# A change to a kernel

A Trainium2 kernel in Tile for eight cores. Each change is traced through the code before it is run; then its result is given, and at the end why.

## The inputs

From the reference program:

~~~python
D_MODEL = 1024
BATCH = 1
SEQ = 512
DEPTH = 1
GDN_HEADS = 4
GDN_HEAD_DIM = 128
GDN_WIDTH = GDN_HEADS * GDN_HEAD_DIM
CONV_WIDTH = 4
GDN_CHUNK = 64
DSA_HEADS = 4
DSA_HEAD_DIM = 128
DSA_WIDTH = DSA_HEADS * DSA_HEAD_DIM
Q_RANK = 256
KV_RANK = 256
IDX_HEADS = 16
IDX_DIM = 64
IDX_TOPK_MAX = 256
Q_BLOCK = 128
REL_BUCKETS = 32
REL_MAX_DIST = 1024
PEER_HEADS = 8
PEER_KEYS = 128
PEER_EXPERTS = PEER_KEYS * PEER_KEYS
PEER_KEY_DIM = 256
PEER_TOPK = 16
PEER_BLOCK = 128
MIX_WIDTH = GDN_WIDTH + DSA_WIDTH
IN_SPLIT_SIZES = (GDN_WIDTH, GDN_WIDTH, GDN_WIDTH, GDN_WIDTH, GDN_HEADS, GDN_HEADS,
                  Q_RANK, KV_RANK, IDX_DIM, IDX_HEADS)
IN_WIDTH = sum(IN_SPLIT_SIZES)
EPS = 1e-6
F32 = jnp.float32
kernel_name = "hybrid_gdn_dsa_peer_block"
~~~

## The kernel

This version passes the check below. Parts that the changes do not touch are left out, as marked.

~~~python
import math
import numpy as np
import ml_dtypes
import concourse.bass as bass
from contextlib import ExitStack
from concourse import mybir
F32 = mybir.dt.float32
BF16 = mybir.dt.bfloat16
U32 = mybir.dt.uint32
AF = mybir.ActivationFunctionType
OP = mybir.AluOpType
AX = mybir.AxisListType
RG = [list(range(8))]
NEG = -1.0e30
EPS = 1e-6
LNEXP = "natural_log_exp_and_others"
REGIONS = [(0, 1, 0, 16), (1, 1, 16, 8), (2, 2, 24, 5), (4, 4, 34, 3), (8, 8, 46, 1)]
NCAND = 54
# ... lines 19 to 21 left out
def _bf(a):
    return np.ascontiguousarray(np.asarray(a, np.float32).astype(ml_dtypes.bfloat16))
# ... lines 24 to 30 left out
def _const_tables():
    i = np.arange(128)
    r, c = i[:, None], i[None, :]
    ident = (r == c).astype(np.float32)
# ... lines 35 to 38 left out
    for L in (8, 16, 32, 64):
# ... lines 40 to 46 left out
    cf = {"identf": ident, "triu": (r <= c).astype(np.float32), "onesf": np.ones((128, 128))}
# ... lines 48 to 50 left out
    code = np.zeros(NCAND, np.uint32)
# ... lines 52 to 55 left out
    cu = np.concatenate([np.arange(128, dtype=np.uint32), code])
    cu = np.ascontiguousarray(np.broadcast_to(cu[None], (128, 128 + NCAND)))
# ... lines 58 to 62 left out
def _bucket_onehot():
# ... lines 64 to 74 left out
    return _bf(e)
def kernel(tc, ins, outs):
    nc = tc.nc
    V, S, G, T, Q = nc.vector, nc.scalar, nc.gpsimd, nc.tensor, nc.sync
    pid = nc.sync.partition_id()
    hd = nc.s_assert_within(pid >> 1, 0, 3)
    pidg = nc.gpsimd.partition_id()
    hdg = nc.s_assert_within(pidg >> 1, 0, 3)
    cbn, OB, cfn, OF, cun, cmn = _const_tables()
    cb_d = nc.inline_tensor(cbn, name="cst_b")
    cf_d = nc.inline_tensor(cfn, name="cst_f")
# ... lines 86 to 91 stand in the diff
        P0 = top.enter_context(tc.sbuf_pool(name="persist", bufs=1))
        PSG = top.enter_context(tc.psum_pool(name="psg", bufs=3))
        PSD = top.enter_context(tc.psum_pool(name="psd", bufs=3))
        PU = top.enter_context(tc.psum_pool(name="pu", bufs=2))
        def pg_(shape, dt=F32):
            return PSG.tile(shape, dt, name="psg", tag="psg")
        def pd_(shape, dt=F32):
            return PSD.tile(shape, dt, name="psd", tag="psd")
        def sb(pool, shape, dt, name):
            return pool.tile(shape, dt, name=name)
        cb = sb(P0, list(cbn.shape), BF16, "cb")
        cf = sb(P0, list(cfn.shape), F32, "cf")
        cu = sb(P0, list(cun.shape), U32, "cu")
        def CB(k):
            o, w = OB[k]
            return cb[:, o:o + w]
        def CF(k):
            o, w = OF[k]
            return cf[:, o:o + w]
# ... lines 111 to 114 left out
        S.preload_act_table_set(LNEXP)
        PE_ = top.enter_context(tc.sbuf_pool(name="early", bufs=1))
        wd = PE_.tile([128, 8, 600], BF16, name="wd", offset=0)
        wqi = PE_.tile([128, 2, 1024], BF16, name="wqi", offset=9600)
        wqd = PE_.tile([128, 2, 16, 2, 64], BF16, name="wqd", offset=13696)
        wg = PE_.tile([128, 8, 384], BF16, name="wg", offset=21888)
        hx = PE_.tile([128, 8, 8, 64], BF16, name="hx", offset=28032)
        wq = PE_.tile([128, 8, 2048], BF16, name="wq", offset=0)
        vexp = PE_.tile([128, 16, 1024], BF16, name="vexp", offset=0)
        kT = sb(P0, [128, 16, 128], BF16, "kT")
# ... lines 125 to 132 stand in the diff
        PRL = MS.enter_context(tc.sbuf_pool(name="stream", bufs=3))
        PD2 = MS.enter_context(tc.sbuf_pool(name="d2", bufs=8))
        PG1 = MS.enter_context(tc.sbuf_pool(name="g1", bufs=16))
        def m(shape, dt, name):
            return sb(PM, shape, dt, name)
        def d2(shape, dt, name):
# ... lines 139 to 208 stand in the diff
        r1b = m([128, 64], F32, "r1b")
        rsq(r1b[:], pr1[:], 1024.0)
# ... lines 211 to 286 stand in the diff
        cqT = m([128, 2, 64], F32, "cqT")
        for b in range(2):
            V.scalar_tensor_tensor(cqT[:, b, :], pcv2[:, b, :], gq[:, b:b + 1], crs[:, 0, :], OP.mult, OP.mult)
        cqh = m([128, 2, 64], BF16, "cqh")
# ... lines 291 to 311 stand in the diff
        V.memset(pvz[:, 0:3], 0.0)
        zr = d2([64, 512], F32, "zr")
        qT = m([128, 512], BF16, "qT")
# ... lines 315 to 320 stand in the diff
                T.matmul(pj[:].rearrange("p (r t) -> p r t", r=8), lhsT=wg[:, k, j * 128:(j + 1) * 128], rhs=hx[:, :, k, :], start=(k == 0), stop=(k == 7))
            return pj
        def conv(j, dst):
            pcv = pg_([128, 512])
            for i in range(4):
                T.matmul(pcv[:], lhsT=dg[:, j * 4 + i, :], rhs=pp[:, j, i:i + 512], start=(i == 0), stop=(i == 3))
# ... lines 327 to 347 stand in the diff
            V.tensor_scalar(xab[pr_, 4:8], gv[pr_, f, 1, :], -1.0, None, OP.mult)
        xm = m([128, 8], F32, "xm")
        V.tensor_scalar(xm[:], xab[:], 0.0, None, OP.max)
        xa = m([128, 8], F32, "xa")
        V.scalar_tensor_tensor(xa[:], xm[:], -2.0, xab[:], OP.mult, OP.add)
        S.activation(xa[:], xa[:], AF.Exp)
        S.activation(xa[:], xa[:], AF.Ln, bias=onec[:])
        sp = m([128, 8], F32, "sp")
# ... lines 356 to 361 stand in the diff
        gc = m([128, 8], F32, "gc")
        V.tensor_copy(gc[:], pgt[:])
        Gc, Gt, lnb = gc[:, 0:4], gc[:, 4:8], sp[:, 4:8]
        GN = m([128, 4], F32, "GN")
        V.tensor_scalar(GN[:], Gc, -1.0, None, OP.mult)
        GL = m([128, 4], F32, "GL")
# ... lines 368 to 376 stand in the diff
                T.matmul(pss[:, j * 4 + t:j * 4 + t + 1], lhsT=sq[:, j, t * 128:(t + 1) * 128], rhs=CB("ones")[:, 0:1], start=True, stop=True)
        lnr = m([128, 8], F32, "lnr")
        S.activation(lnr[:], pss[:], AF.Ln, bias=epsc[:])
        bs = m([128, 4], F32, "bs")
        FA = m([128, 4], F32, "FA")
        FQ = m([128, 4], F32, "FQ")
        V.scalar_tensor_tensor(FA[:], lnr[:, 4:8], -0.5, GL[:], OP.mult, OP.add)
        V.scalar_tensor_tensor(bs[:], lnr[:, 4:8], -0.5, GN[:], OP.mult, OP.add)
        V.scalar_tensor_tensor(FQ[:], lnr[:, 0:4], -0.5, GQ[:], OP.mult, OP.add)
# ... lines 386 to 405 left out
        I_ = CB("ident")
        def mm4(terms):
            p = pg_([128, 4, 128])
            for t in range(4):
                for n, (l, r) in enumerate(terms):
                    la = l[:, t, :] if l is not None else I_
                    ra = r[:, t, :] if r is not None else I_
                    T.matmul(p[:, t, :], lhsT=la, rhs=ra, start=(n == 0), stop=(n == len(terms) - 1))
            return p
        def ev(p, name, eng, scale=None):
            d = g1k([128, 4, 128], BF16, name)
            if eng is S:
                S.activation(d[:], p[:], AF.Copy, scale=(1.0 if scale is None else scale))
            elif scale is None:
                V.tensor_copy(d[:], p[:])
            else:
                V.tensor_scalar(d[:], p[:], scale, None, OP.mult)
            return d
# ... lines 424 to 426 left out
        X = g1k([128, 4, 128], BF16, "X")
# ... lines 428 to 431 left out
        Ao = {}
        for L in (8, 16, 32, 64):
# ... lines 434 to 446 left out
        Y = ev(mm4([(P1T, X4), (None, P1)]), "Y8", V)
# ... lines 448 to 463 left out
        pkn = pg_([128, 4, 128], BF16)
        for t in range(4):
            T.transpose(pkn[:, t, :], kTt[:, t * 128:(t + 1) * 128], I_)
        kbg = m([128, 4, 128], BF16, "kbg")
        ktl = m([128, 4, 128], BF16, "ktl")
        V.tensor_tensor(kbg[:], pkn[:], sc[:, 0:4].unsqueeze(2).to_broadcast([128, 4, 128]), OP.mult)
        V.tensor_tensor(ktl[:], pkn[:], sc[:, 4:8].unsqueeze(2).to_broadcast([128, 4, 128]), OP.mult)
        pvn = pg_([128, 4, 64], BF16)
        for t in range(4):
            T.transpose(pvn[:, t, :], vT[:, t * 128:(t + 1) * 128], CB("ident")[0:64, 0:64])
# ... lines 474 to 480 stand in the diff
            Y = Yn
        WTn = ev(mm4([(kbg, Y)]), "WTn", S, -1.0)
        osq = m([64, 512], BF16, "osq")
        a2i = m([64, 8, 128], BF16, "a2i")
        a2o = m([64, 8, 128], BF16, "a2o")
        Sf = None
        Sb = None
        for t in range(4):
            pvw = pg_([128, 64])
            T.matmul(pvw[:], lhsT=Y[:, t, :], rhs=vb[:, t, :], start=True, stop=(t == 0))
# ... lines 491 to 505 left out
            po = pg_([64, 128])
# ... lines 507 to 509 left out
            S.activation(osq[:, t * 128:(t + 1) * 128], po[:], AF.Square)
            V.tensor_tensor(a2i[:, 2 * t:2 * t + 2, 0:64], po[:].rearrange("p (a b) -> p a b", a=2), zg[:, t * 128:(t + 1) * 128].rearrange("p (a b) -> p a b", a=2), OP.mult)
            if t < 3:
                Sf, Sb = Sn, Sbn
# ... lines 514 to 520 stand in the diff
        a2v = a2o[:].rearrange("p (h f) c -> p h f c", f=2)
        oss = m([64, 4, 64], F32, "oss")
        V.tensor_tensor(oss[:], a2v[:, :, 0, 64:128], a2v[:, :, 1, 64:128], OP.add)
        rsq(oss[:], oss[:], 128.0)
# ... lines 525 to 543 stand in the diff
            lw = qst[:, 2 * hp:2 * hp + 2, :].rearrange("p a b -> p (a b)")
            T.matmul(pi[:], lhsT=lw, rhs=ago[:, :, 128:192], start=True, stop=False)
            T.matmul(pi[:], lhsT=lw, rhs=ago[:, :, 192:256], start=False, stop=True)
# ... lines 547 to 579 stand in the diff
            T.matmul(pf[:], lhsT=relb[:, :], rhs=eb[:, c2 * 512:(c2 + 1) * 512], start=True, stop=True)
            ft = PRL.tile([4, 512], BF16, name="ft", tag="pb")
            S.copy(ft[:], pf[:])
            Q.dma_start(out=ftab[:, c2 * 512:(c2 + 1) * 512], in_=ft[:])
        fap = ftab[:, :]
        for h in range(4):
            Q.dma_start(out=btile[(h % 2) * 64:(h % 2) * 64 + 64, h // 2, :], in_=bass.AP(fap.tensor, 448 + h * 1024 - pid * 64, [[1, 64], [1, 512]]))
        wkT = d2([128, 4, 2, 128], BF16, "wkT")
        pkt = pd_([128, 8, 128], BF16)
        for h in range(4):
# ... lines 590 to 597 stand in the diff
                T.matmul(pqh[:, h, :], lhsT=wqu[:, b, h * 128:(h + 1) * 128], rhs=cqh[:, b, :], start=(b == 0), stop=(b == 1))
        qh = m([128, 4, 64], BF16, "qh")
        S.activation(qh[:], pqh[:], AF.Copy, scale=128.0 ** -0.5)
        pqq = pd_([128, 2, 256])
# ... lines 602 to 604 left out
        qq = m([128, 2, 256], BF16, "qq")
        S.copy(qq[:], pqq[:])
        ckn = d2([128, 4, 256], BF16, "ckn")
        for b in range(2):
            pn = pd_([128, 4, 128], BF16)
# ... lines 610 to 629 stand in the diff
            ptp = pd_([128, 4, 128], BF16)
            for kb in range(4):
                T.transpose(ptp[:, kb, :], pb[:, kb * 128:(kb + 1) * 128], I_)
            S.copy(pTt[:, :, pr2 * 128:(pr2 + 1) * 128], ptp[:])
        ppc = pd_([128, 2, 256])
        for b in range(2):
# ... lines 636 to 653 stand in the diff
            for h in range(4):
                T.matmul(px2[:, db, :], lhsT=woB[:, h, db * 128:(db + 1) * 128], rhs=obT[:, h, :], start=(n == 0), stop=False)
                n += 1
            for h in range(4):
                T.matmul(px2[:, db, :], lhsT=woA[:, h, db * 128:(db + 1) * 128], rhs=oa[:, h, :], start=False, stop=(h == 3))
        V.tensor_tensor(x2T[:], px2[:], xoT[:], OP.add)
        sq2 = g1k([128, 8, 64], BF16, "sq2")
        S.activation(sq2[:], x2T[:], AF.Square)
        pn2 = pd_([128, 64])
        for db in range(8):
            T.matmul(pn2[:], lhsT=CB("ones"), rhs=sq2[:, db, :], start=(db == 0), stop=(db == 7))
        r2 = m([128, 64], F32, "r2")
        rsq(r2[:], pn2[:], 1024.0)
        x2g = d2([128, 8, 64], F32, "x2g")
# ... lines 668 to 699 stand in the diff
            for j in range(8):
                hs = hf * 8 + j
# ... lines 702 to 709 stand in the diff
            ps2 = pd_([128, 2, 128])
            for h4 in range(4):
                h = hh * 4 + h4
                for sd in range(2):
                    T.matmul(ps2[h4 * 32:(h4 + 1) * 32, sd, :], lhsT=qy[:, 2 * h + sd, p2 * 32:(p2 + 1) * 32], rhs=kT[:, sd * 8 + h, :], start=True, stop=True, tile_position=(0, h4 * 32))
            spk = PR.tile([128, 2, 128], F32, name="spk")
            V.scalar_tensor_tensor(spk[:].bitcast(U32), ps2[:].bitcast(U32), 0xFFFFFF80, cu[:, 0:128].unsqueeze(1).to_broadcast([128, 2, 128]), OP.bitwise_and, OP.bitwise_or)
# ... lines 717 to 758 left out
        for p2 in range(2):
# ... lines 760 to 766 left out
            for p1 in range(2):
# ... lines 768 to 775 left out
                for t4 in range(4):
# ... lines 777 to 780 left out
                    S.copy(gsrc[:, :, t4 * 4:t4 * 4 + 4].rearrange("j c t -> j t c"), pg[:])
                p = p2 * 2 + p1
                gdst = sb(PP, [128, 8, 256], BF16, "gdst%d" % p)
                with tc.collective(replica_groups=RG, shared_outs=[gdst[:]], sems=1) as cc:
                    (rs_,) = cc.sems
                    cc.remote_dma_broadcast_einops(gdst[:], gsrc[:].rearrange("j (c i) t -> j c (i t)", c=8), remote_sem=rs_, rearrange="R p S f -> S p R f")
                    cc.wait_inc(rs_, 16, acquire=[gdst[:]])
                Gd.append(gdst)
        for e in range(16):
            pa = PU.tile([128, 8, 64], F32, name="pu")
# ... lines 791 to 797 stand in the diff
            a_ = act[:].rearrange("j i (r q) -> j i r q", r=8)[:, :, :, p * 16:(p + 1) * 16]
            g_ = Gd[p][:].rearrange("j r (i t) -> j i r t", t=16)
            for i in range(16):
                V.tensor_tensor(ag[:, i], a_[:, i], g_[:, i], OP.mult)
            ysrc = PR.tile([128, 8, 8, 16], BF16, name="ysrc")
            for hf in range(2):
                py = pg_([128, 4, 128])
                for d in range(4):
                    db = hf * 4 + d
# ... lines 807 to 813 left out
            with tc.collective(replica_groups=RG, shared_outs=[yd[:]], sems=1) as cc:
                (rs_,) = cc.sems
                cc.remote_dma_broadcast_einops(yd[:], ysrc[:].rearrange("p s d t -> p s (d t)"), remote_sem=rs_, rearrange="R p S f -> S p R f")
                cc.wait_inc(rs_, 16, acquire=[yd[:]])
# ... lines 818 to 839 left out
            with tc.collective(replica_groups=RG, shared_outs=[odst[:]], sems=1) as cc:
                (rs_,) = cc.sems
                cc.remote_dma_broadcast_einops(odst[:], osrc[:], remote_sem=rs_, repeat="R p f -> S p R f")
                cc.wait_inc(rs_, 16, acquire=[odst[:]])
            Q.dma_start(out=out_v[p], in_=odst[:])
~~~

## The check

Each version is built for the chip and then run in the instruction-level simulator with its race detector on. The run must end, and the outputs must be finite and agree with the reference within bounds. A version can fail by a data race, a semaphore race, a deadlock, NaN or inf, wrong values, a read of memory that it has not written, or a refusal by the build. The simulator fills memory that was never written with NaN and refuses most reads of bytes that still belong to an earlier tile. Tile gives a tile its slot at its first write; tiles of one tag take their slots in the order in which the code first writes them, while other ready work may be reordered; a deadlock over slots is found when the kernel is built.

## Change 1, to the kernel above

~~~diff
--- before.py
+++ after.py
@@ -86,6 +86,7 @@
     cu_d = nc.inline_tensor(cun, name="cst_u")
     cm_d = nc.inline_tensor(cmn, name="cst_causal")
     eb_d = nc.inline_tensor(_bucket_onehot(), name="cst_bucket")
+    oh_d = nc.inline_tensor(_bf(np.broadcast_to(np.eye(4).reshape(1, 16), (128, 16))), name="cst_onehot")
     ftab = nc.dram_tensor("ftab", [4, 1024], BF16)
     top = ExitStack()
     with top:
@@ -125,8 +126,10 @@
         UT = sb(P0, [128, 8, 2048], BF16, "UT")
         h2T = sb(P0, [128, 8, 64], BF16, "h2T")
         x2T = sb(P0, [128, 8, 64], F32, "x2T")
-        vTa = sb(P0, [128, 14], F32, "vTa")
-        vTb = sb(P0, [128, 29], F32, "vTb")
+        vTa = sb(P0, [128, 8], F32, "vTa")
+        vTc = sb(P0, [128, 6], F32, "vTc")
+        vTb = sb(P0, [128, 13], F32, "vTb")
+        vTd = sb(P0, [128, 16], F32, "vTd")
         MS = ExitStack()
         PM = MS.enter_context(tc.sbuf_pool(name="mixer", bufs=1))
         PUN = MS.enter_context(tc.sbuf_pool(name="ustage", bufs=4))
@@ -139,70 +142,93 @@
             return PD2.tile(shape, dt, name=name, tag="d2")
         def g1k(shape, dt, name):
             return PG1.tile(shape, dt, name=name, tag="g1")
+        SYNC = mybir.DependencyInfo(mybir.DependencyClass.Sync, mybir.DependencyReason.DATA)
+        bulk = []
+        def after(ins, prior):
+            tc.add_manual_dep(ins.ins, prior.ins.name, SYNC, reason="paced load")
+            return ins
+        def bulk_load(out, in_, depth=3):
+            d = Q.dma_start(out=out, in_=in_)
+            if len(bulk) >= depth:
+                after(d, bulk[-depth])
+            bulk.append(d)
+            return d
         x2d = ins["x"][0]
         w_in = ins["w_in"][0].rearrange("(k p) c -> p k c", p=128)
+        cw = ins["conv_w"][0]
         xo = d2([64, 1024], BF16, "xo")
-        vra = m([14, 128], BF16, "vra")
-        vrb = m([29, 128], BF16, "vrb")
+        vrl = m([8, 128], BF16, "vrl")
+        vra = m([6, 128], BF16, "vra")
+        vrb = m([13, 128], BF16, "vrb")
+        vrd = m([16, 128], BF16, "vrd")
+        alr = m([128, 2], BF16, "alr")
+        relb = m([33, 4], BF16, "relb")
+        etile = sb(P0, [128, 16], F32, "etile")
         V.memset(vrb[:], 0.0)
+        V.memset(relb[:], NEG)
+        V.memset(etile[:], math.e)
         Q.dma_start(out=xo[:], in_=x2d[bass.ds(pid * 64, 64), :])
         S.dma_start(out=cb[:], in_=cb_d[:, :])
-        S.dma_start(out=vra[0:8, :], in_=ins["ln1_g"][0].rearrange("(k p) -> k p", p=128))
-        Q.dma_start(out=wd[:], in_=w_in[:, :, 2048:2648])
-        Q.dma_start(out=cf[:], in_=cf_d[:, :])
-        G.dma_start(out=vra[8:10, :], in_=ins["q_norm_g"][0].rearrange("(k p) -> k p", p=128))
-        G.dma_start(out=vra[10:12, :], in_=ins["kv_norm_g"][0].rearrange("(k p) -> k p", p=128))
-        for j in range(2):
-            G.dma_start(out=vra[12:13, 64 * j:64 * j + 64], in_=ins["idx_ln_g"][0:1, :])
-            G.dma_start(out=vra[13:14, 64 * j:64 * j + 64], in_=ins["idx_ln_b"][0:1, :])
-        wg2 = w_in[:, :, 0:1024].rearrange("p k (g c) -> p k g c", g=2)
-        for g in range(2):
-            Q.dma_start(out=wg[:, :, g * 128:(g + 1) * 128], in_=w_in[:, :, bass.ds(hd * 128 + g * 512, 128)])
-        Q.dma_start(out=wg[:, :, 256:320], in_=w_in[:, :, bass.ds(pid * 64 + 1536, 64)])
-        Q.dma_start(out=wg[:, :, 320:384], in_=w_in[:, :, bass.ds(pid * 64 + 1024, 64)])
-        cw = ins["conv_w"][0]
+        S.dma_start(out=vrl[:], in_=ins["ln1_g"][0].rearrange("(k p) -> k p", p=128))
+        S.dma_start(out=vra[0:2, :], in_=ins["q_norm_g"][0].rearrange("(k p) -> k p", p=128))
+        S.dma_start(out=vra[2:4, :], in_=ins["kv_norm_g"][0].rearrange("(k p) -> k p", p=128))
+        for row, nm in ((4, "idx_ln_g"), (5, "idx_ln_b")):
+            S.dma_start(out=vra[row:row + 1, :].rearrange("o (j d) -> o j d", j=2), in_=ins[nm][0:1, :].unsqueeze(1).to_broadcast([1, 2, 64]))
+        Q.dma_start(out=wd[:, 0:4, :], in_=w_in[:, 0:4, 2048:2648])
+        Q.dma_start(out=wd[:, 4:8, :], in_=w_in[:, 4:8, 2048:2648])
         G.dma_start(out=vrb[0:4, :], in_=cw[:, bass.ds(hdg * 128, 128)])
         G.dma_start(out=vrb[4:8, :], in_=cw[:, bass.ds(hdg * 128 + 512, 128)])
         G.dma_start(out=vrb[8:12, 64:128], in_=cw[:, bass.ds(pidg * 64 + 1024, 64)])
         G.dma_start(out=vrb[12:13, 0:64], in_=ins["gdn_norm_g"][0:1, bass.ds((pidg & 1) * 64, 64)])
-        G.dma_start(out=vrb[13:21, :], in_=ins["ln2_g"][0].rearrange("(k p) -> k p", p=128))
-        G.dma_start(out=vrb[21:29, :], in_=ins["final_g"].rearrange("(k p) -> k p", p=128))
-        alr = m([128, 2], BF16, "alr")
         G.dma_start(out=alr[:, 0:1], in_=bass.AP(ins["a_log"][:, :].tensor, hdg + 0, [[0, 128], [1, 1]]))
         G.dma_start(out=alr[:, 1:2], in_=bass.AP(ins["dt_bias"][:, :].tensor, hdg + 0, [[0, 128], [1, 1]]))
-        Q.dma_start(out=wqi[:], in_=ins["w_qidx_up"][0].rearrange("(k p) c -> p k c", p=128))
-        relb = m([33, 4], BF16, "relb")
-        V.memset(relb[:], NEG)
-        G.dma_start(out=relb[0:32, :], in_=ins["rel_bias"][:, :])
+        Q.dma_start(out=cf[:], in_=cf_d[:, :])
+        for g in (1, 0):
+            Q.dma_start(out=wg[:, :, g * 128:(g + 1) * 128], in_=w_in[:, :, bass.ds(hd * 128 + g * 512, 128)])
         eb = d2([33, 1024], BF16, "eb")
-        Q.dma_start(out=eb[:], in_=eb_d[:, :])
         wqu = m([128, 2, 512], BF16, "wqu")
         wkv = m([128, 2, 1024], BF16, "wkv")
-        Q.dma_start(out=wqu[:], in_=ins["w_q_up"][0].rearrange("(k p) c -> p k c", p=128))
-        Q.dma_start(out=wkv[:], in_=ins["w_kv_up"][0].rearrange("(k p) c -> p k c", p=128))
         cmask = m([128, 256], F32, "cmask")
-        for j in range(2):
-            Q.dma_start(out=cmask[j * 64:j * 64 + 64, :], in_=cm_d[:, bass.ds(448 + j * 256 - pid * 64, 256)])
+        ohr = m([128, 4], BF16, "ohr")
         knat = []
-        for nm in ("peer_sub_keys_1", "peer_sub_keys_2"):
-            kn = PUN.tile([128, 8, 128], BF16, name="kn", tag="un")
-            Q.dma_start(out=kn[:], in_=ins[nm][0].rearrange("h k d -> k h d"))
-            knat.append(kn)
-        Q.dma_start(out=cu[:], in_=cu_d[:, :])
+        def loads2(prior):
+            after(Q.dma_start(out=wqi[:, 0], in_=ins["w_qidx_up"][0, 0:128, :]), prior)
+            Q.dma_start(out=wqi[:, 1], in_=ins["w_qidx_up"][0, 128:256, :])
+            Q.dma_start(out=ohr[:], in_=oh_d[:, bass.ds(hd * 4, 4)])
+            Q.dma_start(out=wg[:, :, 256:320], in_=w_in[:, :, bass.ds(pid * 64 + 1536, 64)])
+            Q.dma_start(out=wg[:, :, 320:384], in_=w_in[:, :, bass.ds(pid * 64 + 1024, 64)])
+        def loads3(prior):
+            bulk.append(after(Q.dma_start(out=wqu[:], in_=ins["w_q_up"][0].rearrange("(k p) c -> p k c", p=128)), prior))
+            Q.dma_start(out=relb[0:32, :], in_=ins["rel_bias"][:, :])
+            Q.dma_start(out=vrd[0:8, :], in_=ins["ln2_g"][0].rearrange("(k p) -> k p", p=128))
+            Q.dma_start(out=vrd[8:16, :], in_=ins["final_g"].rearrange("(k p) -> k p", p=128))
+            for j in range(2):
+                Q.dma_start(out=cmask[j * 64:j * 64 + 64, :], in_=cm_d[:, bass.ds(448 + j * 256 - pid * 64, 256)])
+            bulk_load(eb[:], eb_d[:, :])
+            for k in range(2):
+                bulk_load(wkv[:, k], ins["w_kv_up"][0, k * 128:(k + 1) * 128, :])
+            for nm in ("peer_sub_keys_1", "peer_sub_keys_2"):
+                kn = PUN.tile([128, 8, 128], BF16, name="kn", tag="un")
+                for f in range(2):
+                    bulk_load(kn[:, f * 4:f * 4 + 4, :], ins[nm][0, f * 4:f * 4 + 4].rearrange("h k d -> k h d"))
+                knat.append(kn)
+            bulk_load(cu[:], cu_d[:, :])
         def rsq(out, in_, n):
             p = out.shape[0]
             S.activation(out, in_, AF.Ln, scale=1.0 / n, bias=epsc[0:p, :])
             S.activation(out, out, AF.Exp, scale=-0.5)
+        man = ExitStack()
+        man.enter_context(tc.manual_schedule(engines={mybir.EngineType.PE, mybir.EngineType.Activation, mybir.EngineType.DVE, mybir.EngineType.SP}))
         xoT = m([128, 8, 64], BF16, "xoT")
         pxo = pd_([128, 8, 64], BF16)
         for k in range(8):
             T.transpose(pxo[:, k, :], xo[:, k * 128:(k + 1) * 128], CB("ident")[0:64, 0:64])
+        pvl = pg_([128, 8], BF16)
+        T.transpose(pvl[:, :], vrl[:, :], CB("ident")[0:8, 0:8])
         sqx = g1k([128, 8, 64], BF16, "sqx")
         S.activation(sqx[:], pxo[:], AF.Square)
-        pva = pg_([128, 14], BF16)
-        T.transpose(pva[:, :], vra[:, :], CB("ident")[0:14, 0:14])
-        V.tensor_copy(vTa[:], pva[:])
-        g1, gq, gkv, gig, gib = vTa[:, 0:8], vTa[:, 8:10], vTa[:, 10:12], vTa[:, 12:13], vTa[:, 13:14]
+        V.tensor_copy(vTa[:, 0:8], pvl[:])
+        g1, gq, gkv, gig, gib = vTa[:, 0:8], vTc[:, 0:2], vTc[:, 2:4], vTc[:, 4:5], vTc[:, 5:6]
         pr1 = pd_([128, 64])
         for k in range(8):
             T.matmul(pr1[:], lhsT=CB("ones"), rhs=sqx[:, k, :], start=(k == 0), stop=(k == 7))
@@ -211,76 +237,92 @@
         xog = d2([128, 8, 64], F32, "xog")
         V.tensor_tensor(xog[:], pxo[:], g1.unsqueeze(2).to_broadcast([128, 8, 64]), OP.mult)
         S.copy(xoT[:], pxo[:])
-        hf_ = d2([128, 8, 64], F32, "hf")
-        V.tensor_tensor(hf_[:], xog[:], r1b[:].unsqueeze(1).to_broadcast([128, 8, 64]), OP.mult)
         hhi = m([128, 8, 64], BF16, "hhi")
         hlo = m([128, 8, 64], BF16, "hlo")
-        V.tensor_copy(hhi[:], hf_[:])
-        with tc.collective(replica_groups=RG, shared_outs=[hx[:]], sems=1) as cc:
+        r1v = r1b[:].unsqueeze(1).to_broadcast([128, 8, 64])
+        hin = V.tensor_tensor(hhi[:], xog[:], r1v, OP.mult)
+        with tc.collective(replica_groups=RG, shared_outs=[hx[:]], sems=1, stream="c1") as cc:
             (rs_,) = cc.sems
             cc.remote_dma_broadcast_einops(hx[:].rearrange("p r k t -> p r (k t)"), hhi[:].rearrange("p k t -> p (k t)"), remote_sem=rs_, repeat="R p f -> S p R f")
             cc.wait_inc(rs_, 16, acquire=[hx[:]])
+        loads2(hin)
+        hf_ = d2([128, 8, 64], F32, "hf")
+        V.tensor_tensor(hf_[:], xog[:], r1v, OP.mult)
         V.tensor_tensor(hlo[:], hf_[:], hhi[:], OP.subtract)
+        pva = pg_([128, 6], BF16)
+        T.transpose(pva[:, :], vra[:, :], CB("ident")[0:6, 0:6])
+        V.tensor_copy(vTc[:], pva[:])
+        pvb = pg_([128, 13], BF16)
+        T.transpose(pvb[:, :], vrb[:, :], CB("ident")[0:13, 0:13])
+        V.tensor_copy(vTb[:, 0:13], pvb[:])
+        cvT, ggd, g2, gf = vTb[:, 0:12], vTb[0:64, 12:13], vTd[:, 0:8], vTd[:, 8:16]
+        dg = m([128, 12, 128], BF16, "dg")
+        for j in (4, 5, 6, 7, 0, 1, 2, 3, 8, 9, 10, 11):
+            G.tensor_scalar(dg[:, j, :], CB("ident"), cvT[:, j:j + 1], None, OP.mult)
         pkx = pd_([64, 64])
-        pwn = pd_([64, 24])
+        pwn = pg_([64, 24])
         pcv2 = pd_([128, 4, 64])
-        for k in range(8):
-            for jj, xx in enumerate((hhi, hlo)):
-                T.matmul(pkx[:], lhsT=wd[:, k, 520:584], rhs=xx[:, k, :], start=(k == 0 and jj == 0), stop=(k == 7 and jj == 1))
-        for b in range(2):
-            for k in range(8):
-                T.matmul(pcv2[:, 2 + b, :], lhsT=wd[:, k, 264 + b * 128:392 + b * 128], rhs=hhi[:, k, :], start=(k == 0), stop=(k == 7))
-        for k in range(8):
-            for jj, xx in enumerate((hhi, hlo)):
-                T.matmul(pwn[:, 0:16], lhsT=xx[:, k, :], rhs=wd[:, k, 584:600], start=(k == 0 and jj == 0), stop=(k == 7 and jj == 1))
         for k in range(8):
             T.matmul(pwn[:, 16:24], lhsT=hhi[:, k, :], rhs=wd[:, k, 0:8], start=(k == 0), stop=(k == 7))
         for b in range(2):
             for k in range(8):
-                for jj, xx in enumerate((hhi, hlo)):
-                    T.matmul(pcv2[:, b, :], lhsT=wd[:, k, 8 + b * 128:136 + b * 128], rhs=xx[:, k, :], start=(k == 0 and jj == 0), stop=(k == 7 and jj == 1))
+                T.matmul(pcv2[:, 2 + b, :], lhsT=wd[:, k, 264 + b * 128:392 + b * 128], rhs=hhi[:, k, :], start=(k == 0), stop=(k == 7))
+        n = 0
+        for xx in (hhi, hlo):
+            for k in range(8):
+                T.matmul(pkx[:], lhsT=wd[:, k, 520:584], rhs=xx[:, k, :], start=(n == 0), stop=(n == 15))
+                n += 1
         kx = m([64, 64], F32, "kx")
         V.tensor_copy(kx[:], pkx[:])
+        n = 0
+        for xx in (hhi, hlo):
+            for k in range(8):
+                T.matmul(pwn[:, 0:16], lhsT=xx[:, k, :], rhs=wd[:, k, 584:600], start=(n == 0), stop=(n == 15))
+                n += 1
         pxc = pg_([128, 2, 64])
         T.matmul(pxc[:, 0, :], lhsT=CF("cen")[0:64, :], rhs=kx[:], start=True, stop=True)
         ksq = m([128, 64], F32, "ksq")
         S.activation(ksq[:], pxc[:, 0, :], AF.Square)
+        csq = g1k([128, 4, 64], BF16, "csq")
+        S.activation(csq[:, 2:4], pcv2[:, 2:4], AF.Square)
         T.matmul(pxc[:, 1, :], lhsT=CF("onesf"), rhs=ksq[:], start=True, stop=True)
-        krs = m([128, 64], F32, "krs")
-        rsq(krs[:], pxc[:, 1, :], 128.0)
-        kxf = m([128, 64], F32, "kxf")
-        V.tensor_tensor(kxf[:], pxc[:, 0, :], krs[:], OP.mult)
-        V.tensor_scalar(kxf[:], kxf[:], gig, gib, OP.mult, OP.add)
-        agi = m([128, 256], BF16, "agi")
-        ago = m([128, 8, 256], BF16, "ago")
-        V.tensor_copy(agi[:, 128:192], kxf[:])
-        V.tensor_tensor(agi[:, 192:256], kxf[:], agi[:, 128:192], OP.subtract)
-        csq = g1k([128, 4, 64], BF16, "csq")
-        S.activation(csq[:], pcv2[:], AF.Square)
         pcr = pg_([128, 2, 64])
-        for j in range(2):
-            for b in range(2):
-                T.matmul(pcr[:, j, :], lhsT=CB("ones"), rhs=csq[:, 2 * j + b, :], start=(b == 0), stop=(b == 1))
-        crs = m([128, 2, 64], F32, "crs")
-        rsq(crs[:], pcr[:], 256.0)
         for b in range(2):
-            V.scalar_tensor_tensor(agi[:, b * 64:b * 64 + 64], pcv2[:, 2 + b, :], gkv[:, b:b + 1], crs[:, 1, :], OP.mult, OP.mult)
-        with tc.collective(replica_groups=RG, shared_outs=[ago[:]], sems=1) as cc:
-            (rs_,) = cc.sems
-            cc.remote_dma_broadcast_einops(ago[:], agi[:], remote_sem=rs_, repeat="R p f -> S p R f")
-            cc.wait_inc(rs_, 16, acquire=[ago[:]])
+            T.matmul(pcr[:, 1, :], lhsT=CB("ones"), rhs=csq[:, 2 + b, :], start=(b == 0), stop=(b == 1))
         wdx = m([64, 24], F32, "wdx")
         V.tensor_copy(wdx[:], pwn[:])
         pwd = pg_([128, 24])
         T.matmul(pwd[:], lhsT=CF("dup")[0:64, :], rhs=wdx[:], start=True, stop=True)
-        gsi = m([128, 4, 2, 2], F32, "gsi")
-        gso = m([128, 8, 2], F32, "gso")
-        for f in range(2):
-            V.tensor_copy(gsi[:, :, f, :], pwd[:, 16:24].rearrange("p (c h) -> p h c", c=2))
-        with tc.collective(replica_groups=RG, shared_outs=[gso[:]], sems=1) as cc:
+        krs = m([128, 64], F32, "krs")
+        rsq(krs[:], pxc[:, 1, :], 128.0)
+        crs = m([128, 2, 64], F32, "crs")
+        rsq(crs[:, 1, :], pcr[:, 1, :], 256.0)
+        agi = m([128, 272], BF16, "agi")
+        ago = m([128, 8, 272], BF16, "ago")
+        V.tensor_copy(agi[:, 256:264], pwd[:, 16:24])
+        V.tensor_tensor(agi[:, 264:272], pwd[:, 16:24], agi[:, 256:264], OP.subtract)
+        kxf = m([128, 64], F32, "kxf")
+        V.tensor_tensor(kxf[:], pxc[:, 0, :], krs[:], OP.mult)
+        V.tensor_scalar(kxf[:], kxf[:], gig, gib, OP.mult, OP.add)
+        for b in range(2):
+            V.scalar_tensor_tensor(agi[:, b * 64:b * 64 + 64], pcv2[:, 2 + b, :], gkv[:, b:b + 1], crs[:, 1, :], OP.mult, OP.mult)
+        V.tensor_copy(agi[:, 128:192], kxf[:])
+        agd = V.tensor_tensor(agi[:, 192:256], kxf[:], agi[:, 128:192], OP.subtract)
+        with tc.collective(replica_groups=RG, shared_outs=[ago[:]], sems=1, stream="c2") as cc:
             (rs_,) = cc.sems
-            cc.remote_dma_broadcast_einops(gso[:], gsi[:].rearrange("p h f c -> p (h f) c"), remote_sem=rs_, rearrange="R p S f -> S p R f")
-            cc.wait_inc(rs_, 16, acquire=[gso[:]])
+            cc.remote_dma_broadcast_einops(ago[:], agi[:], remote_sem=rs_, repeat="R p f -> S p R f")
+            cc.wait_inc(rs_, 16, acquire=[ago[:]])
+        loads3(agd)
+        for b in range(2):
+            n = 0
+            for xx in (hhi, hlo):
+                for k in range(8):
+                    T.matmul(pcv2[:, b, :], lhsT=wd[:, k, 8 + b * 128:136 + b * 128], rhs=xx[:, k, :], start=(n == 0), stop=(n == 15))
+                    n += 1
+        S.activation(csq[:, 0:2], pcv2[:, 0:2], AF.Square)
+        for b in range(2):
+            T.matmul(pcr[:, 0, :], lhsT=CB("ones"), rhs=csq[:, b, :], start=(b == 0), stop=(b == 1))
+        rsq(crs[:, 0, :], pcr[:, 0, :], 256.0)
         wrow = m([128, 8], F32, "wrow")
         for j in range(2):
             V.tensor_scalar(wrow[64 * j:64 * j + 64, :], pwd[64 * j:64 * j + 64, 0:16].rearrange("p (a b) -> p a b", b=2)[:, :, j], 1.0 / 32, None, OP.mult)
@@ -291,21 +333,11 @@
         cql = m([128, 2, 64], BF16, "cql")
         V.tensor_copy(cqh[:], cqT[:])
         V.tensor_tensor(cql[:], cqT[:], cqh[:], OP.subtract)
-        for b in range(2):
-            for j in range(2):
-                G.tensor_copy(wqd[:, b, :, j, :], wqi[:, b, :].rearrange("p (h d) -> p h d", d=64))
-        pvb = pg_([128, 29], BF16)
-        T.transpose(pvb[:, :], vrb[:, :], CB("ident")[0:29, 0:29])
-        V.tensor_copy(vTb[:], pvb[:])
-        cvT, ggd, g2, gf = vTb[:, 0:12], vTb[0:64, 12:13], vTb[:, 13:21], vTb[:, 21:29]
-        dg = m([128, 12, 128], BF16, "dg")
-        for j in range(12):
-            G.tensor_scalar(dg[:, j, :], CB("ident"), cvT[:, j:j + 1], None, OP.mult)
         al = m([128, 2], F32, "al")
-        V.tensor_copy(al[:], alr[:])
+        G.tensor_copy(al[:], alr[:])
         nea = m([128, 1], F32, "nea")
-        S.activation(nea[:], al[:, 0:1], AF.Exp)
-        V.tensor_scalar(nea[:], nea[:], -1.0, None, OP.mult)
+        G.tensor_tensor(nea[:], etile[:, 0:1], al[:, 0:1], OP.pow)
+        G.tensor_scalar(nea[:], nea[:], -1.0, None, OP.mult)
         pp = m([128, 2, 515], BF16, "pp")
         pvz = m([128, 515], BF16, "pvz")
         V.memset(pp[:, :, 0:3], 0.0)
@@ -315,6 +347,10 @@
         kTt = m([128, 512], BF16, "kTt")
         vT = m([64, 512], BF16, "vT")
         zg = m([64, 512], F32, "zg")
+        sq = m([128, 2, 512], BF16, "sq")
+        for b in range(2):
+            for j in range(2):
+                G.tensor_copy(wqd[:, b, :, j, :], wqi[:, b, :].rearrange("p (h d) -> p h d", d=64))
         def proj(j):
             pj = pg_([128, 512])
             for k in range(8):
@@ -327,21 +363,14 @@
             S.activation(dst[:], pcv[:], AF.Silu)
         pk_ = proj(1)
         V.tensor_copy(pp[:, 1, 3:515], pk_[:])
-        pq_ = proj(0)
-        S.copy(pp[:, 0, 3:515], pq_[:])
-        conv(1, kTt)
-        conv(0, qT)
-        pz_ = proj(2)
-        V.tensor_copy(pvz[64:128, 3:515], pz_[64:128, :])
-        S.activation(zr[:], pz_[0:64, :], AF.Silu)
-        pcv = pg_([64, 512])
-        for i in range(4):
-            T.matmul(pcv[:], lhsT=dg[64:128, 8 + i, 64:128], rhs=pvz[64:128, i:i + 512], start=(i == 0), stop=(i == 3))
-        S.activation(vT[:], pcv[:], AF.Silu)
-        S.preload_act_table_set(LNEXP)
-        G.tensor_scalar(zg[:], zr[:], ggd, None, OP.mult)
+        gso = m([128, 2, 8, 4], F32, "gso")
+        gsr = m([128, 2, 8], F32, "gsr")
+        gsf = m([128, 8, 8], F32, "gsf")
+        V.tensor_tensor(gsf[:], ago[:, :, 256:264], ago[:, :, 264:272], OP.add)
+        V.tensor_tensor(gso[:], gsf[:].rearrange("p r (c h) -> p c r h", c=2), ohr[:].unsqueeze(1).unsqueeze(1).to_broadcast([128, 2, 8, 4]), OP.mult)
+        V.reduce_sum(gsr[:], gso[:], axis=AX.X)
         xab = m([128, 8], F32, "xab")
-        gv = gso[:].rearrange("p (t f) c -> p f c t", f=2)
+        gv = gsr[:].rearrange("p c (t f) -> p f c t", f=2)
         for f in range(2):
             pr_ = slice(f * 64, f * 64 + 64)
             V.tensor_scalar(xab[pr_, 0:4], gv[pr_, f, 0, :], al[pr_, 1:2], None, OP.add)
@@ -356,6 +385,11 @@
         V.tensor_tensor(sp[:], xm[:], xa[:], OP.add)
         gt = m([128, 4], F32, "gt")
         V.tensor_scalar(gt[:], sp[:, 0:4], nea[:], None, OP.mult)
+        pq_ = proj(0)
+        S.copy(pp[:, 0, 3:515], pq_[:])
+        pz_ = proj(2)
+        S.activation(zr[:], pz_[0:64, :], AF.Silu)
+        V.tensor_copy(pvz[64:128, 3:515], pz_[64:128, :])
         pgt = pg_([128, 8])
         T.matmul(pgt[:, 0:4], lhsT=CF("triu"), rhs=gt[:], start=True, stop=True)
         T.matmul(pgt[:, 4:8], lhsT=CF("onesf"), rhs=gt[:], start=True, stop=True)
@@ -368,9 +402,30 @@
         V.tensor_tensor(GL[:], Gc, lnb, OP.subtract)
         GQ = m([128, 4], F32, "GQ")
         V.tensor_scalar(GQ[:], Gc, math.log(128.0 ** -0.5), None, OP.add)
-        sq = m([128, 2, 512], BF16, "sq")
+        conv(1, kTt)
         V.tensor_tensor(sq[:, 1, :], kTt[:], kTt[:], OP.mult)
+        conv(0, qT)
         V.tensor_tensor(sq[:, 0, :], qT[:], qT[:], OP.mult)
+        pcv = pg_([64, 512])
+        for i in range(4):
+            last_conv = T.matmul(pcv[:], lhsT=dg[64:128, 8 + i, 64:128], rhs=pvz[64:128, i:i + 512], start=(i == 0), stop=(i == 3))
+        S.activation(vT[:], pcv[:], AF.Silu)
+        S.preload_act_table_set(LNEXP)
+        qst = d2([128, 16, 64], BF16, "qst")
+        for hf in range(2):
+            pq = pd_([128, 8, 64])
+            for hh in range(8):
+                h = hf * 8 + hh
+                n = 0
+                for b in range(2):
+                    lw = wqd[:, b, h].rearrange("p j d -> p (j d)")
+                    for xx in (cqh, cql):
+                        T.matmul(pq[:, hh, :], lhsT=lw, rhs=xx[:, b, :], start=(n == 0), stop=(n == 3))
+                        n += 1
+            S.copy(qst[:, hf * 8:hf * 8 + 8, :], pq[:])
+            V.tensor_tensor(qst[64:128, hf * 8:hf * 8 + 8, :], pq[64:128], qst[64:128, hf * 8:hf * 8 + 8, :], OP.subtract)
+        man.close()
+        G.tensor_scalar(zg[:], zr[:], ggd, None, OP.mult)
         pss = pg_([128, 8])
         for j in (1, 0):
             for t in range(4):
@@ -474,7 +529,7 @@
         vb = m([128, 4, 64], BF16, "vb")
         V.tensor_tensor(vb[:], pvn[:], sc[:, 8:12].unsqueeze(2).to_broadcast([128, 4, 64]), OP.mult)
         for L in (8, 16, 32, 64):
-            NP = ev(mm4([(Ao[L], Y)]), "NP%d" % L, V, -1.0)
+            NP = ev(mm4([(Ao[L], Y)]), "NP%d" % L, S, -1.0)
             Yn = ev(mm4([(YT, NP), (None, Y)]), "Y%d" % (2 * L), V)
             if L < 64:
                 YT = ev(mm4([(NP, YT), (None, YT)]), "YT%d" % (2 * L), S)
@@ -514,7 +569,7 @@
         pos = pg_([64, 512])
         T.matmul(pos[:], lhsT=CB("ones")[0:64, 0:64], rhs=osq[:], start=True, stop=True)
         S.copy(a2i[:, :, 64:128], pos[:].rearrange("p (a b) -> p a b", a=8))
-        with tc.collective(replica_groups=RG, shared_outs=[a2o[:]], sems=1) as cc:
+        with tc.collective(replica_groups=RG, shared_outs=[a2o[:]], sems=1, stream="c3") as cc:
             (rs_,) = cc.sems
             cc.remote_dma_broadcast_einops(a2o[:], a2i[:], remote_sem=rs_, rearrange="R p S f -> S p R f")
             cc.wait_inc(rs_, 16, acquire=[a2o[:]])
@@ -525,19 +580,6 @@
         oa = m([128, 4, 64], BF16, "oa")
         for f in range(2):
             V.tensor_tensor(oa[f * 64:(f + 1) * 64], a2v[:, :, f, 0:64], oss[:], OP.mult)
-        qst = d2([128, 16, 64], BF16, "qst")
-        for hf in range(2):
-            pq = pd_([128, 8, 64])
-            for hh in range(8):
-                h = hf * 8 + hh
-                n = 0
-                for b in range(2):
-                    lw = wqd[:, b, h].rearrange("p j d -> p (j d)")
-                    for xx in (cqh, cql):
-                        T.matmul(pq[:, hh, :], lhsT=lw, rhs=xx[:, b, :], start=(n == 0), stop=(n == 3))
-                        n += 1
-            S.copy(qst[:, hf * 8:hf * 8 + 8, :], pq[:])
-            V.tensor_tensor(qst[64:128, hf * 8:hf * 8 + 8, :], pq[64:128], qst[64:128, hf * 8:hf * 8 + 8, :], OP.subtract)
         acc = d2([128, 512], F32, "acc")
         for hp in range(8):
             pi = pd_([128, 8, 64])
@@ -547,33 +589,18 @@
             rl = PRL.tile([128, 512], F32, name="rl", tag="rl")
             S.activation(rl[:], pi[:].rearrange("p a b -> p (a b)"), AF.Relu)
             if hp == 0:
-                V.tensor_scalar(acc[:], rl[:], wrow[:, 0:1], None, OP.mult)
+                V.tensor_scalar(acc[:], rl[:], wrow[:, hp:hp + 1], None, OP.mult)
             else:
                 V.scalar_tensor_tensor(acc[:], rl[:], wrow[:, hp:hp + 1], acc[:], OP.mult, OP.add)
         psc = pd_([128, 512])
         T.matmul(psc[:], lhsT=CF("dup"), rhs=acc[:], start=True, stop=True)
         scr = d2([128, 512], F32, "scr")
-        S.copy(scr[:], psc[:])
         st = m([128, 256], F32, "st")
         V.tensor_tensor(st[0:64], psc[0:64, 0:256], cmask[0:64], OP.add)
         V.tensor_tensor(st[64:128], psc[64:128, 256:512], cmask[64:128], OP.add)
-        top8 = m([128, 128], F32, "top8")
-        for r in range(16):
-            V.max(out=top8[:, r * 8:r * 8 + 8], in_=st[:])
-            if r < 15:
-                V.match_replace(out=st[:], in_to_replace=top8[:, r * 8:r * 8 + 8], in_values=st[:], imm_value=-3.0e38)
-        pt = pd_([64, 128])
-        T.matmul(pt[:], lhsT=CF("shift"), rhs=top8[:], start=True, stop=True)
-        mrg = m([64, 128], F32, "mrg")
-        V.tensor_tensor(mrg[:], top8[0:64, :], pt[:, ::-1], OP.max)
-        thr = m([64, 1], F32, "thr")
-        V.tensor_reduce(thr[:], mrg[:], axis=AX.X, op=OP.min)
-        pth = pd_([128, 1])
-        T.matmul(pth[:], lhsT=CF("dup")[0:64, :], rhs=thr[:], start=True, stop=True)
-        thd = m([128, 1], F32, "thd")
-        V.tensor_copy(thd[:], pth[:])
-        mb = d2([128, 512], F32, "mb")
-        V.tensor_scalar(mb[:], scr[:], thd[:], NEG, OP.is_lt, OP.mult)
+        S.copy(scr[:], psc[:])
+        ckT = d2([128, 2, 8, 64], BF16, "ckT")
+        S.copy(ckT[:].rearrange("p b r t -> p r b t"), ago[:, :, 0:128].rearrange("p r (b t) -> p r b t", b=2))
         btile = m([128, 2, 512], BF16, "btile")
         for c2 in range(2):
             pf = pd_([4, 512])
@@ -590,8 +617,6 @@
             for b in range(2):
                 T.transpose(pkt[:, h * 2 + b, :], wkv[:, b, h * 256:h * 256 + 128], I_)
         S.copy(wkT[:].rearrange("p h b c -> p (h b) c"), pkt[:])
-        ckT = d2([128, 2, 8, 64], BF16, "ckT")
-        G.tensor_copy(ckT[:].rearrange("p b r t -> p r b t"), ago[:, :, 0:128].rearrange("p r (b t) -> p r b t", b=2))
         pqh = pd_([128, 4, 64])
         for h in range(4):
             for b in range(2):
@@ -610,20 +635,42 @@
             for kb in range(4):
                 T.transpose(pn[:, kb, :], ckT[:, b, 2 * kb:2 * kb + 2, :].rearrange("p r t -> p (r t)"), I_)
             S.copy(ckn[:, :, b * 128:(b + 1) * 128], pn[:])
+        pl2 = []
+        for pr2 in range(2):
+            pl_ = pd_([128, 8, 64])
+            for b in range(2):
+                T.matmul(pl_[:], lhsT=qq[:, b, pr2 * 128:(pr2 + 1) * 128], rhs=ckT[:, b], start=(b == 0), stop=False)
+            T.matmul(pl_[:].rearrange("p a b -> p (a b)"), lhsT=CB("rev"), rhs=btile[:, pr2, :], start=False, stop=True)
+            pl2.append(pl_)
+        top8 = m([128, 128], F32, "top8")
+        for r in range(16):
+            V.max(out=top8[:, r * 8:r * 8 + 8], in_=st[:])
+            if r < 15:
+                V.match_replace(out=st[:], in_to_replace=top8[:, r * 8:r * 8 + 8], in_values=st[:], imm_value=-3.0e38)
+        pt = pd_([128, 129])
+        thr_mm = T.matmul(pt[0:64, 0:128], lhsT=CF("shift"), rhs=top8[:], start=True, stop=True)
+        mrg = m([64, 128], F32, "mrg")
+        V.tensor_tensor(mrg[:], top8[0:64, :], pt[0:64, 127::-1], OP.max)
+        thr = m([64, 1], F32, "thr")
+        V.tensor_reduce(thr[:], mrg[:], axis=AX.X, op=OP.min)
+        T.matmul(pt[:, 128:129], lhsT=CF("dup")[0:64, :], rhs=thr[:], start=True, stop=True)
+        thd = m([128, 1], F32, "thd")
+        V.tensor_copy(thd[:], pt[:, 128:129])
+        mb = d2([128, 512], F32, "mb")
+        V.tensor_scalar(mb[:], scr[:], thd[:], NEG, OP.is_lt, OP.mult)
         pTt = d2([128, 4, 256], BF16, "pTt")
+        lgs, mxs = [], []
         for pr2 in range(2):
-            pl2 = pd_([128, 8, 64])
-            for b in range(2):
-                T.matmul(pl2[:], lhsT=qq[:, b, pr2 * 128:(pr2 + 1) * 128], rhs=ckT[:, b], start=(b == 0), stop=False)
-            T.matmul(pl2[:].rearrange("p a b -> p (a b)"), lhsT=CB("rev"), rhs=btile[:, pr2, :], start=False, stop=True)
             lg = PRL.tile([128, 512], F32, name="lg", tag="rl")
-            V.tensor_tensor(lg[:], pl2[:].rearrange("p a b -> p (a b)"), mb[:], OP.add)
+            V.tensor_tensor(lg[:], pl2[pr2][:].rearrange("p a b -> p (a b)"), mb[:], OP.add)
             mx = PRL.tile([128, 1], F32, name="mx")
-            V.reduce_max(mx[:], lg[:], axis=AX.X)
-            V.tensor_scalar(mx[:], mx[:], -1.0, None, OP.mult)
+            V.tensor_reduce(mx[:], lg[:], axis=AX.X, op=OP.max, negate=True)
+            lgs.append(lg)
+            mxs.append(mx)
+        for pr2 in range(2):
             pe = PRL.tile([128, 512], F32, name="pe", tag="rl")
             sm = PRL.tile([128, 1], F32, name="sm")
-            S.activation(pe[:], lg[:], AF.Exp, bias=mx[:], accum_out=sm[:])
+            S.activation(pe[:], lgs[pr2][:], AF.Exp, bias=mxs[pr2][:], accum_out=sm[:])
             V.reciprocal(sm[:], sm[:])
             pb = PRL.tile([128, 512], BF16, name="pb", tag="pb")
             V.tensor_scalar(pb[:], pe[:], sm[:], None, OP.mult)
@@ -636,18 +683,23 @@
             for kb in range(4):
                 T.matmul(ppc[:, b, :], lhsT=ckn[:, kb, b * 128:(b + 1) * 128], rhs=pTt[:, kb, :], start=(kb == 0), stop=(kb == 3))
         pcs = m([128, 2, 256], BF16, "pcs")
-        S.copy(pcs[:], ppc[:])
+        S.copy(pcs[:, 0], ppc[:, 0])
+        V.tensor_copy(pcs[:, 1], ppc[:, 1])
         pob = pd_([128, 4, 64])
         for h in range(4):
             for b in range(2):
                 T.matmul(pob[:, h, :], lhsT=wkv[:, b, h * 256 + 128:h * 256 + 256], rhs=pcs[:, b, h * 64:(h + 1) * 64], start=(b == 0), stop=(b == 1))
         obT = m([128, 4, 64], BF16, "obT")
         S.copy(obT[:], pob[:])
+        pvd = pd_([128, 16], BF16)
+        T.transpose(pvd[:, :], vrd[:, :], CB("ident")[0:16, 0:16])
+        V.tensor_copy(vTd[:], pvd[:])
         woA = m([128, 4, 1024], BF16, "woA")
         woB = m([128, 4, 1024], BF16, "woB")
         w_out = ins["w_out"][0]
-        Q.dma_start(out=woB[:], in_=w_out[512:1024].rearrange("(r p) d -> p r d", p=128))
-        Q.dma_start(out=woA[:], in_=w_out[0:512].rearrange("(r p) d -> p r d", p=128))
+        for w, o in ((woB, 512), (woA, 0)):
+            for k in range(4):
+                bulk_load(w[:, k], w_out[o + k * 128:o + (k + 1) * 128])
         px2 = pd_([128, 8, 64])
         for db in range(8):
             n = 0
@@ -668,32 +720,38 @@
         V.tensor_tensor(x2g[:], x2T[:], g2.unsqueeze(2).to_broadcast([128, 8, 64]), OP.mult)
         V.tensor_tensor(h2T[:], x2g[:], r2[:].unsqueeze(1).to_broadcast([128, 8, 64]), OP.mult)
         Wqd = ins["peer_w_query"][0].rearrange("(k p) c -> p k c", p=128)
-        for hf in range(2):
-            pk2 = PU.tile([128, 8, 128], BF16, name="pu")
-            for j in range(8):
-                T.transpose(pk2[:, j, :], knat[hf][:, j, :], I_)
-            S.copy(kT[:, hf * 8:hf * 8 + 8, :], pk2[:])
-        for e in range(16):
+        def u_block(e):
             un = PUN.tile([128, 1024], BF16, name="un", tag="un")
-            Q.dma_start(out=un[:], in_=ins["peer_u"][0, e * 128:(e + 1) * 128, :])
+            bulk_load(un[:], ins["peer_u"][0, e * 128:(e + 1) * 128, :])
             pu = PU.tile([128, 8, 128], BF16, name="pu")
             for k in range(8):
                 T.transpose(pu[:, k, :], un[:, k * 128:(k + 1) * 128], I_)
-            (S.copy if e % 2 else V.tensor_copy)(UT[:, :, e * 128:(e + 1) * 128], pu[:])
+            S.copy(UT[:, 0:4, e * 128:(e + 1) * 128], pu[:, 0:4])
+            V.tensor_copy(UT[:, 4:8, e * 128:(e + 1) * 128], pu[:, 4:8])
+        with tc.issue_after(last_conv.ins):
+            for hf in range(2):
+                pk2 = PU.tile([128, 8, 128], BF16, name="pu")
+                for j in range(8):
+                    T.transpose(pk2[:, j, :], knat[hf][:, j, :], I_)
+                S.copy(kT[:, hf * 8:hf * 8 + 8, :], pk2[:])
+            for e in range(4):
+                u_block(e)
         for k in range(8):
-            Q.dma_start(out=wq[:, k, :], in_=Wqd[:, k, :])
+            for f in range(2):
+                bulk_load(wq[:, k, f * 1024:(f + 1) * 1024], Wqd[:, k, f * 1024:(f + 1) * 1024])
+        with tc.issue_after(thr_mm.ins):
+            for e in range(4, 16):
+                u_block(e)
         MS.close()
         PP = top.enter_context(tc.sbuf_pool(name="peer", bufs=1, reuse_waits="tile"))
         PR = top.enter_context(tc.sbuf_pool(name="rot", bufs=2, reuse_waits="tile"))
         hall = sb(PP, [128, 8, 512], BF16, "hall")
-        with tc.collective(replica_groups=RG, shared_outs=[hall[:]], sems=1) as cc:
+        with tc.collective(replica_groups=RG, shared_outs=[hall[:]], sems=1, stream="c1") as cc:
             (rs_,) = cc.sems
             cc.remote_dma_broadcast_einops(hall[:], h2T[:].rearrange("p k t -> p (k t)"), remote_sem=rs_, repeat="R p f -> S p R f")
             cc.wait_inc(rs_, 16, acquire=[hall[:]])
         iotaE = sb(PP, [128, 128, 16], BF16, "iotaE")
         G.tensor_copy(iotaE[:], CB("iota").unsqueeze(2).to_broadcast([128, 128, 16]))
-        etile = sb(PP, [128, 16], F32, "etile")
-        V.memset(etile[:], math.e)
         qy = sb(PP, [128, 16, 64], BF16, "qy")
         for hf in range(2):
             pq = pd_([128, 8, 64])
@@ -702,8 +760,8 @@
                 for k in range(8):
                     T.matmul(pq[:, j, :], lhsT=wq[:, k, hs * 128:(hs + 1) * 128], rhs=h2T[:, k, :], start=(k == 0), stop=(k == 7))
             S.copy(qy[:, hf * 8:hf * 8 + 8, :], pq[:])
-        for e in range(4):
-            Q.dma_start(out=vexp[:, e * 4:(e + 1) * 4, :], in_=ins["peer_v"][0, e * 512:(e + 1) * 512, :].rearrange("(t p) d -> p t d", p=128))
+        for e in range(16):
+            bulk_load(vexp[:, e, :], ins["peer_v"][0, e * 128:(e + 1) * 128, :])
         act = sb(PP, [128, 16, 512], BF16, "act")
         Gd = []
         def route(p2, hh):
@@ -791,7 +849,7 @@
             for k in range(8):
                 T.matmul(pa[:], lhsT=UT[:, k, e * 128:(e + 1) * 128], rhs=hall[:, :, k * 64:(k + 1) * 64], start=(k == 0), stop=(k == 7))
             S.activation(act[:, e, :], pa[:].rearrange("p a b -> p (a b)"), AF.Gelu)
-        S.preload_act_table_set(LNEXP)
+        tc.keep_in_program_order(S.preload_act_table_set(LNEXP))
         out_v = outs[0][0].rearrange("(r q t) d -> q t r d", r=8, t=16)
         for p in range(4):
             ag = PR.tile([128, 16, 8, 16], BF16, name="ag", tag="g4", bufs=3)
~~~

### Trace

1. Hunks in the diff's order.
- `oh_d` is a [128,16] inline table, one flattened 4x4 identity per row.
- `vTa`/`vTb` split into `vTa`(8), `vTc`(6), `vTb`(13), `vTd`(16). Row tiles `vrl`, `vra`, `vrb`, `vrd` follow, and `etile` moves to P0.
- Loads move into `loads2`, `loads3` and `bulk_load`, with manual Sync edges.
- A `manual_schedule` region covers PE, ACT, DVE and SP up to `man.close()`.
- The `gso` collective goes. `agi`/`ago` grow to 272 columns, and `gso`, `gsr`, `gsf` select the head locally.
- `pwn` moves from psd to psg. The matmul groups of `pcv2`, `pcr` and `pwn` are reordered.
- `nea` is computed on GpSimd by `OP.pow`. Gate arithmetic, projections, convolutions and `qst` are reordered.
- `NP` goes to ScalarE. Four of the collectives get `stream=` names.
- `ckT` moves to ScalarE. `pl2` becomes two held tiles, and `pt` becomes [128,129], shared with the old `pth`.
- `mx` uses `negate=True`, and `pcs` is split over two engines.
- `pvd` fills `vTd`. `u_block` and `issue_after` reorder the expert staging; `wq` and `vexp` loads are cut up.

2. Row tiles: is every row written before its transpose? `vrl[:]` takes 8 rows. `vra[0:2]`, `vra[2:4]` and rows 4 and 5 make 6; each of the last two is filled by a source broadcast [1,2,64] into a [1,2,64] view. A repeating source is allowed. `vrb` is zeroed and receives rows 0 to 12, `vrd` rows 0:8 and 8:16. The transposes take 8, 6, 13 and 16 rows, so nothing unwritten is read.

3. Names: `g2` and `gf` alias `vTd[:, 0:8]` and `vTd[:, 8:16]` early, while `vTd` is written by `V.tensor_copy(vTd[:], pvd[:])`. The first printed read of `g2` is in `x2g`, traced after that copy, so the RAW edge exists. `gq`, `gkv`, `gig`, `gib` read `vTc`, copied from `pva` before `kxf` and `cqT`. `epsc`, used by `rsq`, is set in left-out lines that have not moved.

4. Manual edges. `after(d, bulk[-depth])` makes a load follow an earlier one. The list begins wqu, eb, wkv0, wkv1: wkv1 is appended at length 3 and waits on wqu. All such edges point backwards in code order. `loads2` waits on `hin`, which needs `xo`, `cb`, `vrl`, all issued before it. `loads3` waits on `agd`, which needs `wd`, `cf`, `vra` and `pwd`; `cf` precedes both on SP. No load needed by `agd` sits behind `loads3`, so SP in program order makes no cycle. `wqi`, `ohr` and the last `wg` slices are in `loads2` and their readers come later.

5. psg, three slots, in first-write order: `pvl`, `pva`, `pvb`, `pwn`, `pxc`, `pcr`, `pwd`, then `proj(1)`. `pwn` needs `pvl` free (copied to `vTa`), `pxc` needs `pva` (copied to `vTc`), `pcr` needs `pvb` (copied to `vTb`). `pwd` is written after `V.tensor_copy(wdx[:], pwn[:])`, the last read of `pwn`. `proj(1)` takes `pxc`'s slot, last read by `kxf`. `proj(0)` takes `pwd`'s, last read by `wrow`; `proj(2)` takes `pcr`'s, last read by the second `rsq`. `pgt` follows `pp[:, 1]`'s copy, and the three convolution tiles follow the readers of `proj(0)`, `proj(2)` and `pgt`. Each reader is earlier in its own program-ordered stream.

6. psd: `pxo`, `pr1`, `pkx`, then `pcv2` in code. In PE order `pcv2` is written before `pkx`, but either way `pxo` must be released only for the third later tile; its readers `xog` and `xoT` are earlier than both. The two `qst` tiles come after `pkx`, `pr1` and `pcv2` have readers traced. No stall without a source.

7. Accumulation. `pwn[:, 16:24]` is a closed group of 8 before `pwn[:, 0:16]` starts. `pcv2[:, 2]` and `[:, 3]` close, are read, and then `[:, 0]` and `[:, 1]` run one after the other. The Trainium skill's PSUM page states that `first_mm` clears bits over the bank, not data, so closed columns keep their sums. With `n` from 0 to 15, start is at 0 and stop at 15. `pcr` half 1 closes before half 0. Same-bank reads by ACT and DVE against PE writes are serialised within a tile.

8. Gate selection. `agi[:, 256:264]` holds the high part and `264:272` the residual of `pwd[:, 16:24]`, laid out as (c h). Old send: slot (h f) to core S, so core S received head S//2. New: `gsf` sums the halves, `"p r (c h) -> p c r h"` gives [128,2,8,4], and `ohr` is row `hd` of the identity, `hd*4 : hd*4+4`. For core 5, hd = 2, `ohr` = 0,0,1,0. The reduction over h gives `gsr[p,c,r]`, and `"p c (t f) -> p f c t"` matches the old view. Values agree to about 16 bits, since high plus residual are both bf16.

9. `nea`: `etile ** al` is exp(a_log), negated afterwards; operands are in SBUF, as GpSimd requires. `V.memset(etile[:], math.e)` is traced earlier. `al` is a GpSimd copy of `alr`, loaded before. Same sign and value as the Exp form.

10. d2, eight slots: `xo`, `xog`, `hf`, `eb`, `zr`, `qst`, `acc`, `scr`, then `ckT`(xo), `wkT`(xog), `ckn`(hf), and for `mb`, `pTt` and `x2g` the slots of `eb`, `zr` and `qst` are released too. `eb` is last read by the `pf` matmuls, traced before `mb`. `zr` is last read by `zg`, and `qst` by the `pi` matmuls. Each comes before `mb` in the code.

11. Do the held `pl2` tiles starve psd? Two slots are held until `lg`, and `pt` takes the third. `lg` needs `mb`, which needs `thd`, read from `pt` itself. No further psd tile lies between `pt` and `lg`; the first is `ptp`, after both `lg`. It does not lock. The rl tag: lg0, lg1, pe0, then pe1 in lg0's slot, which pe0's activation releases.

12. `pt` shape: 129 fp32 is 516 bytes, one bank. `pt[0:64, 127::-1]` runs 127 down to 0, 128 elements, matching `mrg`. The second matmul writes column 128 only, after `thr`, hence after `mrg` has read. `negate=True` is taken as negating the max, replacing a multiplication by -1; the Trainium skill does not say.

13. Staging. `un` has 4 slots: kn, kn, un0, un1, then un2 needs kn0, released by `pk2`. Blocks 0 to 3 follow `last_conv` on PE, 4 to 15 follow `thr_mm`. un4's load waits on a `wq` load, and `wq` at offset 0 overlays `wd`, `wqi`, `wqd`, `wg`, `hx`. Their last users are `proj(2)` and the `qst` matmuls, all before `man.close()`; neither needs un4. `vexp` follows the `qy` matmuls. The chain stays acyclic. `woA`/`woB` loads precede un0 and need no release.

14. Splits: `UT[:, 0:4]` by ACT and `[:, 4:8]` by DVE read one bank of `pu`; `pcs` does likewise on `ppc`. Each pair is of one tile, so the bank tracker orders it. `NP` through ScalarE is a Copy with scale -1.0, the same values.

15. Activation sets: Exp and Ln for `xa` now come before the Silu calls, with the LNEXP preload after the last one; functions get their table load ahead of use, so only cost changes. Space growth is a few hundred bytes per partition and the full total cannot be formed. Stream semantics and `keep_in_program_order` are not visible.

16. Weighing: no certain fault was met. The riskiest new access is `pt[0:64, 127::-1]` beside the held `pl2` slots, closed by the lack of a psd tile between `pt` and `lg`. Remaining doubt lies in the unseen builder calls. The forecast is a pass.

Verdict before the run: it passes the check (chance of passing: 80 in 100).

### Result

The version passed the check.

## Why change 1 passed

A near version produced NaN or inf:

~~~text
concourse.bass_interp.WorkerFailure: Worker process crashed during simulation: 8 (exit code 1)
Worker 8 raised bass_rust.NonfiniteError: agi_347 has 6 nan elements, 0.017233455882352942%
~~~

From that version to this one:

~~~diff
--- before.py
+++ after.py
@@ -300,5 +300,6 @@
         agi = m([128, 272], BF16, "agi")
         ago = m([128, 8, 272], BF16, "ago")
-        V.tensor_copy(agi[:, 256:272].bitcast(F32), pwd[:, 16:24])
+        V.tensor_copy(agi[:, 256:264], pwd[:, 16:24])
+        V.tensor_tensor(agi[:, 264:272], pwd[:, 16:24], agi[:, 256:264], OP.subtract)
         kxf = m([128, 64], F32, "kxf")
         V.tensor_tensor(kxf[:], pxc[:, 0, :], krs[:], OP.mult)
@@ -365,5 +366,7 @@
         gso = m([128, 2, 8, 4], F32, "gso")
         gsr = m([128, 2, 8], F32, "gsr")
-        V.tensor_tensor(gso[:], ago[:, :, 256:272].bitcast(F32).rearrange("p r (c h) -> p c r h", c=2), ohr[:].unsqueeze(1).unsqueeze(1).to_broadcast([128, 2, 8, 4]), OP.mult)
+        gsf = m([128, 8, 8], F32, "gsf")
+        V.tensor_tensor(gsf[:], ago[:, :, 256:264], ago[:, :, 264:272], OP.add)
+        V.tensor_tensor(gso[:], gsf[:].rearrange("p r (c h) -> p c r h", c=2), ohr[:].unsqueeze(1).unsqueeze(1).to_broadcast([128, 2, 8, 4]), OP.mult)
         V.reduce_sum(gsr[:], gso[:], axis=AX.X)
         xab = m([128, 8], F32, "xab")
~~~

The most fragile place is the gate data that now rides in the bf16 tile `agi` instead of its own F32 collective. The near version stored F32 there with `V.tensor_copy(agi[:, 256:272].bitcast(F32), pwd[:, 16:24])`. Each F32 word fills two bf16 elements, and the lower one is mantissa bits. If those bits have the bf16 exponent field all ones and a nonzero fraction, that element reads as a NaN although the F32 value is finite.

The message fits: `agi_347` has 6 NaN elements at 0.017233455882352942%, and 6 of 128 × 272 = 34816 is that percentage. So all of `agi` was counted as bf16 elements. The message gives no position, but the diff leaves every write of columns 0 to 255 as it was and the version after it passed, so the six lie in columns 256 to 271.

The passing lines write real bf16 numbers: `agi[:, 256:264]` takes the rounded value and `agi[:, 264:272]` the residual, `OP.subtract`. The receiver adds them into the F32 tile `gsf`. Both parts are finite when `pwd` is, and their sum keeps about 16 significant bits, enough for this check. The deciding rule is a non-finite scan of each operand in the dtype of the view through which it is read; the collective reads `agi[:]` with no bitcast, so as bf16, which fits the message.

On a chip. No chip run of this version is shown, and a pass in the simulator leaves that open.

The trace in hindsight. The forecast was right. Step 8 decided it: "high plus residual are both bf16" is the correct property, but it was used only for precision; that raw F32 halves would read as NaN in `agi` was not seen.

Step 15 is false: "Space growth is a few hundred bytes". Before padding, `agi` 32, `ago` 256, `gso` 256, `gsr` 64, `gsf` 256, `ohr` 8, `vrl` 256, `vrd` 256 and `etile` 64 come to 1448; less the old `gsi` and `gso`, 64 each, the growth is 1320 bytes per partition.

The pass settles, for the checker, the space, `negate=True`, the stream names, `tc.keep_in_program_order` and the manual edges. Steps 3 and 15 leaned on left-out lines or builder behaviour, and step 12 on a guess about `negate`.

To carry over. When a change packs F32 data into a bf16 tile to share a collective, check whether the tile is scanned for NaN as bf16: the lower half of a finite F32 word can be a bf16 NaN, while a rounded value plus its residual stays finite.
